# A change to a kernel

A Trainium2 kernel in Tile. Each change is traced through the code before it is run; then its result is given, and at the end why.

## The inputs

From the reference program:

~~~python
D_MODEL = 2048
BATCH = 1
SEQ = 256
DEPTH = 1
CTX_LEN = 256
GRID_W = 64
D_CONV = D_MODEL // 2
CONV_WIDTH = 31
CONV_PAD = (CONV_WIDTH - 1) // 2
D_HGRN = D_MODEL // 2
HGRN_HEAD_DIM = 128
HGRN_HEADS = D_HGRN // HGRN_HEAD_DIM
HGRN_CHUNK = 64
D_FF = 4 * D_MODEL
N_MOD = 6
EPS = 1e-6
D_IN = 5 * D_HGRN + 2 * D_CONV + 2 * D_MODEL
kernel_name = 'hybrid_conformer_hgrn2_diffusion_block'
_drawn_inputs = setup_inputs
def setup_inputs(seed: int = 0) -> dict:
    key = jax.random.key(seed)
    ks = jax.random.split(key, 24)
    f32 = jnp.float32
    def nrm(k, shape, scale):
        return jax.random.normal(k, shape, f32) * scale
    def gain(k, shape):
        return 1.0 + 0.05 * jax.random.normal(k, shape, f32)
    return {
        'x': nrm(ks[0], (BATCH, SEQ, D_MODEL), 1.0),
        'c': nrm(ks[1], (BATCH, D_MODEL), 1.0),
        'ctx': nrm(ks[2], (BATCH, CTX_LEN, D_MODEL), 1.0),
        'c_ctx': nrm(ks[3], (D_MODEL,), 1.0),
        'w_mod': nrm(ks[4], (DEPTH, D_MODEL, N_MOD * D_MODEL), 0.5 * D_MODEL ** -0.5),
        'b_mod': nrm(ks[5], (DEPTH, N_MOD * D_MODEL), 0.02),
        'norm_pre_mix': gain(ks[6], (DEPTH, D_MODEL)),
        'norm_post_mix': gain(ks[7], (DEPTH, D_MODEL)),
        'norm_pre_mlp': gain(ks[8], (DEPTH, D_MODEL)),
        'norm_post_mlp': gain(ks[9], (DEPTH, D_MODEL)),
        'w_in': nrm(ks[10], (DEPTH, D_MODEL, D_IN), D_MODEL ** -0.5),
        'conv_dw_w': nrm(ks[11], (DEPTH, CONV_WIDTH, D_CONV), CONV_WIDTH ** -0.5),
        'conv_dw_b': nrm(ks[12], (DEPTH, D_CONV), 0.02),
        'conv_ln_g': gain(ks[13], (DEPTH, D_CONV)),
        'conv_ln_b': nrm(ks[14], (DEPTH, D_CONV), 0.02),
        'conv_pw_w': nrm(ks[15], (DEPTH, D_CONV, D_MODEL), D_CONV ** -0.5),
        'hgrn_lb_logits': nrm(ks[16], (2, DEPTH + 1, D_HGRN), 0.5),
        'hgrn_norm_g': gain(ks[17], (DEPTH, D_HGRN)),
        'hgrn_out_w': nrm(ks[18], (DEPTH, D_HGRN, D_MODEL), D_HGRN ** -0.5),
        'w_out': nrm(ks[19], (DEPTH, D_MODEL, D_MODEL), D_MODEL ** -0.5),
        'mlp_w1': nrm(ks[20], (DEPTH, D_MODEL, D_FF), D_MODEL ** -0.5),
        'mlp_w2': nrm(ks[21], (DEPTH, D_FF, D_MODEL), D_FF ** -0.5),
    }
def setup_inputs(seed=0):
    import zlib
    import numpy as np
    out = dict(_drawn_inputs(seed))
    spreads = {}
    factors = {'ctx': 5.557,
     'c_ctx': 6.981,
     'norm_pre_mix': 3.022,
     'norm_post_mix': 3.584,
     'norm_pre_mlp': 3.554,
     'norm_post_mlp': 3.82,
     'conv_dw_b': 20.792,
     'conv_ln_g': 23.655,
     'conv_ln_b': 61.48,
     'hgrn_lb_logits': 6.371,
     'hgrn_norm_g': 5.442}
    for name, (base, spread) in spreads.items():
        noise = np.random.default_rng([zlib.crc32(name.encode()), seed]).standard_normal(out[name].shape)
        drawn = base * np.exp(spread * noise) if base else spread * noise
        out[name] = __import__('jax').numpy.asarray(drawn.astype(out[name].dtype))
    for name, factor in factors.items():
        out[name] = (out[name] * factor).astype(out[name].dtype)
    return out
~~~

## The kernel

This version passes the check below.

~~~python
import collections
from contextlib import ExitStack
import numpy as np
import concourse.bass as bass
import concourse.tile as tile
from concourse import mybir
F32 = mybir.dt.float32
F32R = mybir.dt.float32r
I32 = mybir.dt.int32
U8 = mybir.dt.uint8
AF = mybir.ActivationFunctionType
ALU = mybir.AluOpType
P = 128
T = 256
D = 2048
KT = D // P
DH = 1024
NH = 8
CW = 31
PAD = 15
GW = 64
ROWS = T // GW
EPS = 1e-6
TW = 1024
PAGE = 1032
NPAGE = 29
AHEAD = 3
PB = 4
LIVE = 3
_PACK = [("c", 16), ("cc", 16), ("bmod", 96), ("g_pm", 16), ("g_qm", 16), ("g_pl", 16), ("g_ql", 16),
         ("dww", 8 * CW), ("dwb", 8), ("lng", 8), ("lnb", 8), ("lbl", 32), ("hng", 8), ("ident", 128), ("sel", 2)]
_OFF = {}
_o = 0
for _n, _w in _PACK:
    _OFF[_n] = (_o, _w)
    _o += _w
NPACK = _o
LEVELS = (1, 2, 4, 8, 16, 32, 64)
class Stream:
    def __init__(self, kn):
        self.kn = kn
        self.items = []
        self.done = 0
        self.ready = collections.deque()
    def add(self, ap, paged=False):
        self.items.append((ap, None, paged))
    def add_gemv(self, ap, fn):
        self.items.append((ap, fn, False))
    def prepare(self):
        ap, fn, paged = self.items[self.done]
        self.done += 1
        kn = self.kn
        nc = kn.nc
        raw = kn.wp.tile([P, TW], F32, name="raw", tag="raw", bufs=5)
        nc.sync.dma_start(raw, ap)
        if fn is not None:
            fn(raw)
            return
        if paged:
            hi, lo = (kn.page(F32R, "wpage")[:, :TW] for i in range(2))
        else:
            hi = kn.wp.tile([P, TW], F32R, name="whi", tag="whi", bufs=AHEAD)
            lo = kn.wp.tile([P, TW], F32R, name="wlo", tag="wlo", bufs=AHEAD)
        nc.scalar.activation(out=hi, in_=raw, func=AF.Copy)
        kn.los.append(nc.vector.tensor_tensor(lo, raw, hi.bitcast(F32), op=ALU.subtract))
        self.ready.append((hi, lo))
    def next(self):
        while len(self.ready) < AHEAD and self.done < len(self.items):
            self.prepare()
        while self.done < len(self.items) and self.items[self.done][1] is not None:
            self.prepare()
        return self.ready.popleft()
class Kernel:
    def __init__(self, ctx, tc, a, out):
        self.tc = tc
        self.nc = tc.nc
        self.a = a
        self.out = out
        self.wp = ctx.enter_context(tc.tile_pool(name="wp", bufs=1))
        self.pg = ctx.enter_context(tc.tile_pool(name="pg", bufs=1))
        self.sp = ctx.enter_context(tc.tile_pool(name="sp", bufs=1))
        self.cp = ctx.enter_context(tc.tile_pool(name="cp", bufs=1))
        self.ps = ctx.enter_context(tc.tile_pool(name="ps", bufs=1, space=bass.MemoryType.PSUM))
        self.bg = collections.deque()
        self.los = []
        self.credit = 0.0
    def push(self, gen):
        self.bg.append(gen)
        return gen
    def pump(self, us):
        self.credit = max(self.credit, min(self.credit + us, 6.0))
        for gen in list(self.bg)[:LIVE]:
            while self.credit > 0:
                try:
                    if True:
                        with self.tc.issue_after(self.los[-1 - 1].ins):
                            cost = next(gen)
                    else:
                        cost = next(gen)
                except StopIteration:
                    self.bg.remove(gen)
                    break
                if cost is None:
                    break
                self.credit -= cost
    def finish(self, gen):
        while gen in self.bg:
            self.credit = 100.0
            self.pump(0.0)
        self.credit = 0.0
    def page(self, dt, name):
        return self.pg.tile([P, PAGE], dt, name=name, tag="page", bufs=NPAGE)
    def bank(self):
        return self.ps.tile([P, 512], F32, name="bank", tag="bank", bufs=8)
    def small(self, n, name):
        if n <= T:
            return self.sp.tile([P, T], F32, name=name, tag="t1", bufs=8)[:, :n]
        if n <= 512:
            return self.sp.tile([P, 512], F32, name=name, tag="t2", bufs=8)[:, :n]
        return self.page(F32, name)[:, :n]
    def at(self, pages, b, n=1):
        return pages[b // PB][:, (b % PB) * T:(b % PB + n) * T]
    def pages(self, n, dt, name):
        return [self.page(dt, f"{name}{j}") for j in range(n)]
    def split(self, src, hi, lo):
        self.nc.scalar.activation(out=hi, in_=src, func=AF.Copy)
        self.nc.vector.tensor_tensor(lo, src, hi.bitcast(F32), op=ALU.subtract)
    def mm3(self, out, w, x, first, last):
        nc = self.nc
        nc.tensor.matmul(out, w[0], x[0], start=first, stop=False)
        nc.tensor.matmul(out, w[0], x[1], start=False, stop=False)
        nc.tensor.matmul(out, w[1], x[0], start=False, stop=last)
    def mm3r(self, out, x, w, first, last):
        nc = self.nc
        nc.tensor.matmul(out, x[0], w[0], start=first, stop=False)
        nc.tensor.matmul(out, x[0], w[1], start=False, stop=False)
        nc.tensor.matmul(out, x[1], w[0], start=False, stop=last)
    def blocks(self, n, x, nk, evac, us, group=2, first=0):
        for b0 in range(first, first + n, group):
            acc = self.bank()
            for j in range(group):
                o = acc[:, j * T:(j + 1) * T]
                for h in range(nk // 8):
                    hi, lo = self.stream.next()
                    for k8 in range(8):
                        k = 8 * h + k8
                        s = slice(k8 * P, (k8 + 1) * P)
                        self.mm3(o, (hi[:, s], lo[:, s]), x(k), k == 0, k == nk - 1)
                    if h < nk // 8 - 1 or j < group - 1:
                        self.pump(us)
            evac(b0, acc)
            self.pump(us)
    def rows(self, x, nk, evac, us):
        accs = [self.bank() for _ in range(4)]
        for k in range(nk):
            hi, lo = self.stream.next()
            for b in range(8):
                s = slice(b * P, (b + 1) * P)
                self.mm3(accs[b // 2][:, (b % 2) * T:(b % 2 + 1) * T], (hi[:, s], lo[:, s]), x(k), k == 0 and b % 2 == 0, k == nk - 1 and b % 2 == 1)
            if k < nk - 1:
                self.pump(us)
        for j in range(4):
            evac(2 * j, accs[j])
        self.pump(us)
    def tokens(self, x, evac, us):
        nc = self.nc
        for g in range(2):
            accs = [self.bank() for _ in range(4)]
            for k in range(KT):
                hi, lo = self.stream.next()
                xh, xl = x(k)
                for tb in range(2):
                    ts_ = slice(tb * P, (tb + 1) * P)
                    for j in range(2):
                        self.mm3r(accs[2 * tb + j], (xh[:, ts_], xl[:, ts_]), (hi[:, j * 512:(j + 1) * 512], lo[:, j * 512:(j + 1) * 512]), k == 0, k == KT - 1)
                if k < KT - 1:
                    self.pump(us)
            for tb in range(2):
                for j in range(2):
                    evac(tb, 2 * g + j, accs[2 * tb + j])
            self.pump(us)
    def cut(self, pages, tb, c):
        return pages[2 * tb + c // 2][:, (c % 2) * 512:(c % 2 + 1) * 512]
    def squares(self, out, src):
        junk = self.small(512, "junk")
        self.nc.scalar.activation(out=junk, in_=src, func=AF.Square, accum_out=out)
    def rstd_tok(self, parts):
        r = self.cp.tile([P, 2], F32, name="rtok", tag="rtok", bufs=4)
        self.nc.vector.tensor_reduce(r, parts.rearrange("p (t n) -> p t n", t=2), axis=mybir.AxisListType.X, op=ALU.add)
        self.rstd(r, r, 1.0 / D)
        return r
    def spread(self, cols, pages):
        nc = self.nc
        for j in range(4):
            ps = self.bank()
            for i in range(4):
                dg = self.small(P, "diag")
                nc.vector.tensor_scalar(out=dg, in0=self.v["ident"], scalar1=cols[:, 4 * j + i:4 * j + i + 1], scalar2=None, op0=ALU.mult)
                nc.tensor.matmul(ps[:, i * P:(i + 1) * P], self.ones, dg, start=True, stop=True)
            nc.scalar.copy(out=pages[j // 2][:, (j % 2) * 512:(j % 2 + 1) * 512], in_=ps)
            yield 1.4
    def rstd(self, ms, out, scale):
        nc = self.nc
        nc.scalar.activation(out=out, in_=ms, func=AF.Sqrt, scale=scale, bias=self.eps)
        nc.vector.reciprocal(out=out, in_=out)
    def run(self):
        nc, a = self.nc, self.a
        pack = self.cp.tile([P, NPACK], F32, name="pack")
        nc.sync.dma_start(pack, a["pack"])
        self.v = {n: pack[:, o:o + w] for n, (o, w) in _OFF.items()}
        v = self.v
        self.ones = self.cp.tile([P, P], F32, name="ones")
        nc.vector.memset(self.ones, 1.0)
        self.mean = self.cp.tile([P, P], F32, name="mean")
        nc.vector.memset(self.mean, 1.0 / DH)
        self.eps = self.cp.tile([P, 1], F32, name="eps")
        nc.vector.memset(self.eps, EPS)
        self.vp = []
        self.modv = self.cp.tile([P, 6 * KT], F32, name="modv")
        cc = pack[:, 0:32]
        sc = self.cp.tile([P, 32], F32, name="silu_c")
        nc.scalar.activation(out=sc, in_=cc, func=AF.Sigmoid)
        nc.vector.tensor_tensor(sc, sc, cc, op=ALU.mult)
        self.sc = sc
        s4 = self.cp.tile([P, KT * 4], F32R, name="s4")
        s4v = s4.rearrange("p (k f) -> p f k", f=4)
        for i in range(2):
            self.split(sc[:, i * 16:(i + 1) * 16], s4v[:, 2 * i, :], s4v[:, 2 * i + 1, :])
        lbl = v["lbl"].rearrange("p (d l h) -> p d l h", d=2, l=2)
        self.lb = self.cp.tile([P, 16], F32, name="lb")
        self.lbm = self.cp.tile([P, 16], F32, name="lbm")
        mx = self.cp.tile([P, 16], F32, name="lb_mx")
        e2 = self.cp.tile([P, 32], F32, name="lb_e")
        e2v = e2.rearrange("p (l d h) -> p l d h", l=2, d=2)
        mxv = mx.rearrange("p (d h) -> p d h", d=2)
        nc.vector.tensor_tensor(mxv, lbl[:, :, 0, :], lbl[:, :, 1, :], op=ALU.max)
        for l in range(2):
            nc.vector.tensor_tensor(e2v[:, l], lbl[:, :, l, :], mxv, op=ALU.subtract)
        nc.scalar.activation(out=e2, in_=e2, func=AF.Exp)
        nc.vector.tensor_tensor(mx, e2[:, 0:16], e2[:, 16:32], op=ALU.add)
        nc.vector.reciprocal(out=mx, in_=mx)
        nc.vector.tensor_tensor(self.lb, e2[:, 0:16], mx, op=ALU.mult)
        nc.vector.tensor_scalar(out=self.lbm, in0=self.lb, scalar1=-1.0, scalar2=1.0, op0=ALU.mult, op1=ALU.add)
        st = self.stream = Stream(self)
        steps = []
        n = 0
        for c in range(4):
            for which in (1, 0):
                for kq in range(8):
                    steps.append((c, which, kq))
                    st.add(a["wm0"][(4 * which + c) * 8 + kq])
                    if kq % 4 == 3 and (c, which, kq) >= (1, 0, 0) and (c, -which, kq) >= (1, -1, 7):
                        steps.append(None)
                        if n % 2 == 0:
                            st.add(a["wi0"][n // 2], paged=True)
                        n += 1
        for j in range((n + 1) // 2, 8):
            st.add(a["wi0"][j])
        gem = [(i, k, h) for i in range(4) for h in range(2) for k in range(KT)]
        gq = collections.deque(gem)
        def gemv(n):
            for _ in range(n):
                if gq:
                    i, k, h = gq.popleft()
                    st.add_gemv(a["wm1"][(i * KT + k) * 2 + h], lambda raw, i=i, k=k, h=h: self.gemv(raw, i, k, h))
        def w_in(b):
            for h in range(2):
                st.add(a["wi1"][2 * b + h])
        for j in range(8, 16):
            st.add(a["wi0"][j])
            gemv(1)
        for b in range(16, 24):
            w_in(b)
            gemv(1)
        for h in range(8):
            w_in(h)
            gemv(2)
            w_in(8 + h)
            gemv(2)
        for b in [*range(40, 48), *range(32, 40), *range(24, 32), *range(48, 80)]:
            w_in(b)
            if b % 7 < 2:
                gemv(1)
        for nm in ("who", "wpw"):
            for b in range(16):
                st.add(a[nm][b])
                if b % 2 == 0:
                    gemv(1)
        for b in range(32):
            st.add(a["wo"][b])
            if b % 2 == 0 and len(gq) > 2 * KT:
                gemv(1)
        assert len(gq) == 2 * KT
        def w1(q):
            for b in range(32):
                st.add(a["w1"][q * 32 + b])
                if b % 6 == 5:
                    gemv(1)
        def w2(q):
            for b in range(32):
                st.add(a["w2"][q * 32 + b])
                if b % 6 == 5:
                    gemv(1)
        for q in range(4):
            w1(q)
            w2(q)
        assert not gq
        bc = lambda r, n: r.rearrange("p (o t) -> p o t", o=1).broadcast_to([P, n, T])
        xt = [self.pages(4, F32, "x") for i in range(2)]
        hh, hl = ([self.pages(4, F32R, "h") for i in range(2)] for j in range(2))
        r4 = self.cp.tile([P, 4], F32, name="r4")
        def norms():
            ssq = self.cp.tile([P, 8], F32, name="ssq0")
            junk = self.page(F32, "junk")[:, :TW]
            for n in range(9):
                if n < 8:
                    i, tb, h = n // 4, n // 2 % 2, n % 2
                    nc.sync.dma_start(xt[i][2 * tb + h][:, :TW], a[("x", "ctx")[i]][tb * P:(tb + 1) * P, h * TW:(h + 1) * TW])
                if n:
                    nc.scalar.activation(out=junk, in_=xt[(n - 1) // 4][(n - 1) % 4][:, :TW], func=AF.Square, accum_out=ssq[:, n - 1:n])
                yield
            nc.vector.tensor_reduce(r4, ssq.rearrange("p (t n) -> p t n", n=2), axis=mybir.AxisListType.X, op=ALU.add)
            self.rstd(r4, r4, 1.0 / D)
            yield
        def hx(i):
            return lambda k: (self.at(hh[i], k), self.at(hl[i], k))
        A = self.cp.tile([P, 2 * KT], F32, name="A")
        Av = A.rearrange("p (i k) -> p i k", i=2)
        B = self.cp.tile([P, 2 * KT], F32, name="B")
        Bv = B.rearrange("p (i k) -> p i k", i=2)
        values = self.values(0, hx)
        turn = self.turn(xt, r4, [Av[:, 0], Av[:, 1]], [Bv[:, 0], Bv[:, 1]], hh, hl)
        def modulate(ch, which, ps):
            row = self.small(512, "row")[0:4, :]
            nc.scalar.copy(out=row, in_=ps[0:4, :])
            yield
            pt = self.bank()
            for j in range(4):
                nc.tensor.matmul(pt[:, 2 * j:2 * j + 2], row[:, j * P:(j + 1) * P], v["sel"][0:4, :], start=True, stop=True)
            dst = Av if which else Bv
            ks = slice(4 * ch, 4 * ch + 4)
            bm = v["bmod"][:, which * KT + 4 * ch:which * KT + 4 * ch + 4]
            for i in range(2):
                nc.vector.tensor_tensor(dst[:, i, ks], pt[:, 0:8].rearrange("p (j i) -> p i j", i=2)[:, i], bm, op=ALU.add)
                if which:
                    nc.vector.scalar_tensor_tensor(dst[:, i, ks], dst[:, i, ks], 1.0, v["g_pm"][:, ks], op0=ALU.add, op1=ALU.mult)
            if not which:
                yield
                next(turn)
                yield
                next(turn)
        late = iter(())
        normed = norms()
        for step in steps:
            if step is None:
                next(values)
                continue
            ch, which, kq = step
            if kq == 0:
                ps = self.bank()
            if ch == 0:
                next(normed, None)
            if kq in (1, 3, 5):
                next(late, None)
            hi, lo = st.next()
            for k2 in range(2):
                k = 2 * kq + k2
                s = slice(k2 * 512, (k2 + 1) * 512)
                w = s4[:, 4 * k:4 * k + 4]
                nc.tensor.matmul(ps[0:4, :], w, hi[:, s], start=(k == 0), stop=False)
                nc.tensor.matmul(ps[0:4, :], w, lo[:, s], start=False, stop=(k == KT - 1))
            if kq == 7:
                late = modulate(ch, which, ps)
                next(late)
        next(values)
        for _ in late:
            pass
        masks = self.cp.tile([P, 7 * P], U8, name="masks")
        mi = self.page(I32, "masks_in")[:, :7 * P]
        nc.gpsimd.dma_start(mi, a["masks"])
        nc.vector.tensor_copy(masks, mi)
        self.masks = masks.rearrange("p (l t) -> p l t", l=7)
        hlat = hx(0)
        for _ in values:
            pass
        for _ in self.values(1, hx):
            pass
        self.qp = self.pages(2, F32, "q")
        def ev_q(b, acc):
            sg = self.small(512, "sg")
            nc.scalar.activation(out=sg, in_=acc, func=AF.Sigmoid)
            nc.vector.scalar_tensor_tensor(self.at(self.qp, b, 2), acc, P ** -0.5, sg, op0=ALU.mult, op1=ALU.mult)
        self.blocks(8, hlat, KT, ev_q, 1.2)
        self.on = []
        self.ended = 0
        heads = []
        for h in range(NH):
            aL, aC = self.bank(), self.bank()
            for d in range(2):
                for hf in range(2):
                    hi, lo = st.next()
                    for i, o in ((1, aC), (0, aL)):
                        for k8 in range(8):
                            k = 8 * hf + k8
                            s = slice(k8 * P, (k8 + 1) * P)
                            self.mm3(o[:, d * T:(d + 1) * T], (hi[:, s], lo[:, s]), hx(i)(k), k == 0, k == KT - 1)
                        if (d, hf, i) != (1, 1, 0):
                            self.pump(1.95)
            e = self.page(F32, "fg")
            nc.scalar.activation(out=e[:, T:3 * T], in_=aL, func=AF.Sigmoid)
            nc.scalar.activation(out=e[:, :TW].rearrange("p (i t) -> p i t", t=T)[:, 0::3, :], in_=aC.rearrange("p (d t) -> p d t", d=2), func=AF.Sigmoid)
            heads.append(self.push(self.head(h, e, self.vp[h // 4])))
            if h > 2:
                self.finish(heads[h - 3])
            self.pump(1.95)
        cgp = self.pages(2, F32, "cg")
        def ev_cg(b, acc):
            nc.scalar.activation(out=self.at(cgp, b, 2), in_=acc, func=AF.Sigmoid)
        self.blocks(8, hlat, KT, ev_cg, 1.1)
        uh = self.pages(2, F32, "uh")
        uv = self.page(F32, "uv")
        RW = GW + 2 * PAD
        uhv = []
        for u in uh:
            nc.gpsimd.memset(u[:, :2 * ROWS * RW], 0.0)
            uhv += [u[:, j * ROWS * RW:(j + 1) * ROWS * RW].rearrange("p (r w) -> p r w", r=ROWS) for j in range(2)]
        uvv = uv[:, :4 * T].rearrange("p (b t) -> p b t", b=4)
        def ev_cv(b, acc):
            sg = self.at(cgp, b, 2)
            if b < 4:
                for j in range(2):
                    nc.vector.tensor_tensor(uhv[b + j][:, :, PAD:PAD + GW], acc[:, j * T:(j + 1) * T].rearrange("p (r w) -> p r w", r=ROWS),
                                            sg[:, j * T:(j + 1) * T].rearrange("p (r w) -> p r w", r=ROWS), op=ALU.mult)
            else:
                nc.vector.tensor_tensor(uvv[:, b - 4:b - 2, :], acc.rearrange("p (b t) -> p b t", b=2), sg.rearrange("p (b t) -> p b t", b=2), op=ALU.mult)
        self.blocks(8, hlat, KT, ev_cv, 1.1)
        conv = self.push(self.conv(uhv, uvv))
        self.sg = self.pages(2, F32, "silu_g")
        def ev_g(b, acc):
            sg = self.small(512, "sg")
            nc.scalar.activation(out=sg, in_=acc, func=AF.Sigmoid)
            for j in range(2):
                s = slice(j * T, (j + 1) * T)
                nc.vector.scalar_tensor_tensor(self.at(self.sg, b + j), acc[:, s], v["hng"][:, b + j:b + j + 1], sg[:, s], op0=ALU.mult, op1=ALU.mult)
        self.blocks(8, hlat, KT, ev_g, 1.1)
        for j in range(2):
            heads.append(self.push(self.readout(j)))
        gp = [[], []]
        def ev_gate(i):
            def ev(b, acc):
                if b % PB == 0:
                    gp[i].append(self.page(F32, "gate"))
                nc.scalar.activation(out=self.at(gp[i], b, 2), in_=acc, func=AF.Sigmoid)
            return ev
        self.blocks(16, hlat, KT, ev_gate(0), 1.1)
        self.blocks(16, hlat, KT, ev_gate(1), 1.1)
        for g in heads:
            self.finish(g)
        def ev_ho(b, acc):
            y = self.at(gp[1], b, 2)
            nc.vector.tensor_tensor(y, acc, y, op=ALU.mult)
        rx = lambda k: (self.at(self.rh, k), self.at(self.rl, k))
        self.blocks(16, rx, 8, ev_ho, 1.2)
        self.finish(conv)
        zh, zl = self.pages(4, F32R, "zh"), self.pages(4, F32R, "zl")
        def ev_pw(b, acc):
            z, y = self.at(gp[0], b, 2), self.at(gp[1], b, 2)
            nc.vector.tensor_tensor(z, acc, z, op=ALU.mult)
            nc.vector.tensor_tensor(z, z, y, op=ALU.add)
            self.split(z, self.at(zh, b, 2), self.at(zl, b, 2))
        cx = lambda k: (self.at(self.ch, k), self.at(self.cl, k))
        self.blocks(16, cx, 8, ev_pw, 1.2)
        xr = self.pages(4, F32, "xr")
        for j in range(4):
            nc.gpsimd.dma_start(xr[j][:, :TW], a["x"][(j // 2) * P:(j // 2 + 1) * P, (j % 2) * TW:(j % 2 + 1) * TW])
        yp = self.pages(4, F32, "y")
        mv = self.modv.rearrange("p (i k) -> p i k", k=KT)
        gain = self.cp.tile([P, KT], F32, name="gain")
        grow = self.pages(2, F32, "gain_row")
        ssq = self.cp.tile([P, 8], F32, name="ssq")
        def add_spread(i, g):
            nc.vector.tensor_tensor(gain, mv[:, i], v[g], op=ALU.mult)
            return self.push(self.spread(gain, grow))
        spread = add_spread(2, "g_qm")
        def ev_wo(tb, c, acc):
            self.finish(spread)
            self.squares(ssq[:, 4 * tb + c:4 * tb + c + 1], acc)
            nc.vector.tensor_tensor(self.cut(yp, tb, c), acc, grow[c // 2][:, (c % 2) * 512:(c % 2 + 1) * 512], op=ALU.mult)
        zx = lambda k: (self.at(zh, k), self.at(zl, k))
        self.tokens(zx, ev_wo, 1.4)
        A2 = self.cp.tile([P, KT], F32, name="A2")
        nc.vector.scalar_tensor_tensor(A2, mv[:, 4], 1.0, v["g_pl"], op0=ALU.add, op1=ALU.mult)
        r = self.rstd_tok(ssq)
        ssq2 = self.cp.tile([P, 8], F32, name="ssq2")
        for tb in range(2):
            for c in range(4):
                x1 = self.cut(xr, tb, c)
                nc.vector.scalar_tensor_tensor(x1, self.cut(yp, tb, c), r[:, tb:tb + 1], x1, op0=ALU.mult, op1=ALU.add)
                self.squares(ssq2[:, 4 * tb + c:4 * tb + c + 1], x1)
        r = self.rstd_tok(ssq2)
        h2h, h2l = self.pages(4, F32R, "h2h"), self.pages(4, F32R, "h2l")
        turn = self.turn([xr], r, [A2], [mv[:, 3]], [h2h], [h2l])
        next(turn)
        next(turn)
        def h2_first(k):
            if k % 2 == 0:
                next(turn, None)
            return h2x(k)
        h2x = lambda k: (self.at(h2h, k), self.at(h2l, k))
        y2 = self.pages(4, F32, "y2")
        hid = {}
        def up(q):
            uh_, ul_ = [], []
            hid[q] = (uh_, ul_)
            def ev(b, acc):
                if b % PB == 0:
                    uh_.append(self.page(F32R, "hidh"))
                    ul_.append(self.page(F32R, "hidl"))
                r = self.small(512, "relu")
                nc.scalar.activation(out=r, in_=acc, func=AF.Relu)
                sq = self.small(512, "rsq")
                nc.scalar.activation(out=sq, in_=r, func=AF.Square)
                self.split(sq, self.at(uh_, b, 2), self.at(ul_, b, 2))
            self.rows(h2x if q else h2_first, KT, ev, 1.4)
            self.blocks(8, h2x, KT, ev, 1.4, first=8)
        def down(q):
            uh_, ul_ = hid[q]
            def ev(tb, c, acc):
                y = self.cut(y2, tb, c)
                if q == 0:
                    nc.scalar.copy(out=y, in_=acc)
                elif q < 3:
                    nc.vector.tensor_tensor(y, acc, y, op=ALU.add)
                else:
                    self.finish(spread)
                    s = self.small(512, "ysum")
                    nc.vector.tensor_tensor(s, acc, y, op=ALU.add)
                    self.squares(ssq[:, 4 * tb + c:4 * tb + c + 1], s)
                    nc.vector.tensor_tensor(y, s, grow[c // 2][:, (c % 2) * 512:(c % 2 + 1) * 512], op=ALU.mult)
            self.tokens(lambda k: (self.at(uh_, k), self.at(ul_, k)), ev, 1.4)
        for q in range(3):
            up(q)
            down(q)
        up(3)
        spread = add_spread(5, "g_ql")
        down(3)
        r = self.rstd_tok(ssq)
        for tb in range(2):
            for c in range(4):
                x1 = self.cut(xr, tb, c)
                nc.vector.scalar_tensor_tensor(x1, self.cut(y2, tb, c), r[:, tb:tb + 1], x1, op0=ALU.mult, op1=ALU.add)
                nc.sync.dma_start(self.out[tb * P:(tb + 1) * P, c * 512:(c + 1) * 512], x1)
    def turn(self, xs, r, A, B, hh, hl):
        nc = self.nc
        dg = self.small(2 * P * len(xs), "diag")
        for j in range(2 * len(xs)):
            nc.vector.tensor_scalar(out=dg[:, j * P:(j + 1) * P], in0=self.v["ident"], scalar1=r[:, j:j + 1], scalar2=None, op0=ALU.mult)
        for k in range(0, KT, 2):
            for i, x in enumerate(xs):
                ps = self.bank()
                for j in range(2):
                    for tb in range(2):
                        o = (k + j) % 8 * P
                        nc.tensor.matmul(ps[:, j * T + tb * P:j * T + (tb + 1) * P], x[2 * tb + k // 8][:, o:o + P], dg[:, (2 * i + tb) * P:(2 * i + tb + 1) * P],
                                         start=True, stop=True)
                t = self.small(512, "turned")
                for j in range(2):
                    nc.scalar.activation(out=t[:, j * T:(j + 1) * T], in_=ps[:, j * T:(j + 1) * T], func=AF.Identity, scale=A[i][:, k + j:k + j + 1], bias=B[i][:, k + j:k + j + 1])
                self.split(t, self.at(hh[i], k, 2), self.at(hl[i], k, 2))
            yield
    def gemv(self, raw, i, k, h):
        nc = self.nc
        if k == 0:
            self.accv = self.page(F32, "gacc")
        acc = self.accv[:, :TW]
        s = self.sc[:, k:k + 1]
        if k == 0:
            nc.vector.tensor_scalar(out=acc, in0=raw, scalar1=s, scalar2=None, op0=ALU.mult)
        else:
            nc.vector.scalar_tensor_tensor(acc, raw, s, acc, op0=ALU.mult, op1=ALU.add)
        if k == KT - 1:
            self.bg.appendleft(self.gathered(acc, (2 + i) * KT + 8 * h))
    def gathered(self, acc, o):
        yield None
        nc = self.nc
        ps = self.bank()
        for j in range(8):
            nc.tensor.matmul(ps[:, j:j + 1], acc[:, j * P:(j + 1) * P], self.ones[:, 0:1], start=True, stop=True)
        nc.vector.tensor_tensor(self.modv[:, o:o + 8], ps[:, 0:8], self.v["bmod"][:, o:o + 8], op=ALU.add)
    def values(self, ch, hx):
        nc = self.nc
        accs = [self.bank() for _ in range(4)]
        for kq in range(8):
            hi, lo = self.stream.next()
            for k2 in range(2):
                k = 2 * kq + k2
                s = slice(k2 * 512, (k2 + 1) * 512)
                for i in range(2):
                    xh, xl = hx(i)(k)
                    for tb in range(2):
                        ts_ = slice(tb * P, (tb + 1) * P)
                        o = accs[2 * i + tb]
                        nc.tensor.matmul(o, xh[:, ts_], hi[:, s], start=(k == 0), stop=False)
                        nc.tensor.matmul(o, xh[:, ts_], lo[:, s], start=False, stop=False)
                        nc.tensor.matmul(o, xl[:, ts_], hi[:, s], start=False, stop=(k == KT - 1))
                if k2 == 0:
                    yield
            if kq == 7:
                self.vp.append(self.pages(2, F32, f"v{ch}"))
                for i in range(2):
                    for tb in range(2):
                        nc.scalar.copy(out=self.vp[ch][i][:, tb * 512:(tb + 1) * 512], in_=accs[2 * i + tb])
            yield
    def head(self, h, e, vp):
        nc = self.nc
        ev = e[:, :TW].rearrange("p (i t) -> p i t", t=T)
        for d in range(2):
            s = e[:, 2 * d * T:2 * (d + 1) * T]
            nc.vector.tensor_scalar(out=s, in0=s, scalar1=self.lbm[:, 8 * d + h:8 * d + h + 1], scalar2=self.lb[:, 8 * d + h:8 * d + h + 1],
                                    op0=ALU.mult, op1=ALU.add)
        yield 0.7
        x6 = self.sp.tile([P, 6 * T], F32, name="x6", tag="x6", bufs=2)
        nc.scalar.activation(out=x6[:, 0:2 * T], in_=e[:, 0:2 * T], func=AF.Copy, scale=-1.0, bias=1.0)
        nc.scalar.activation(out=x6[:, 4 * T:6 * T], in_=e[:, 2 * T:4 * T], func=AF.Copy, scale=-1.0, bias=1.0)
        q = self.at(self.qp, h)
        nc.vector.tensor_tensor(x6[:, 2 * T:4 * T].rearrange("p (i t) -> p i t", t=T), ev[:, 2:0:-1, :],
                                q.rearrange("p (o t) -> p o t", o=1).broadcast_to([P, 2, T]), op=ALU.mult)
        ks = self.small(T, "ksum")
        nc.vector.tensor_tensor(ks, x6[:, T:2 * T], x6[:, 4 * T:5 * T], op=ALU.add)
        yield 1.0
        sc = self.small(512, "sc")
        sc4 = sc.rearrange("p (c t) -> p c t", c=4)
        def halves(o, step, n, m):
            return bass.AP(x6.tensor, x6.offset + o, [x6.ap[0], [2 * m, n // (2 * m)], [step + m, 2], [1, m]])
        for n, m in enumerate((0, 1, 2, 4, 8, 16, 32, 64, 128)):
            if 0 < m < 128:
                left = self.small(T, "left")
                nc.scalar.copy(out=left.rearrange("p (n s m) -> p n s m", s=2, m=m), in_=halves(T, 3 * T, T, m))
            yield None
            ps = self.bank()
            for b in range(2):
                if m == 0:
                    w, r = ks[:, b * P:(b + 1) * P], q[:, b * P:(b + 1) * P]
                elif m < 128:
                    w, r = left[:, b * P:(b + 1) * P], halves(2 * T + b * P, T, P, m)
                else:
                    w = x6[:, T:T + P] if b == 0 else x6[:, 4 * T + P:5 * T]
                    r = x6[:, 3 * T + P:4 * T] if b == 0 else x6[:, 2 * T:2 * T + P]
                nc.tensor.matmul(ps[:, b * P:(b + 1) * P], w, r, start=True, stop=True)
            pv = ps[:, :T].rearrange("p (b t) -> p b t", b=2)
            if m == 0:
                nc.scalar.copy(out=sc4[:, 0::3, :], in_=pv)
            elif m == 128:
                nc.scalar.copy(out=sc4[:, 1:3, :], in_=pv)
            else:
                nc.vector.copy_predicated(sc4[:, 0::3, :], self.masks[:, n - 1:n, :].broadcast_to([P, 2, P]), pv)
            if m == 0:
                continue
            lo = x6[:, 0:3 * T].rearrange("p (n w) -> p n w", w=2 * m)[:, :, 0:m]
            hi = x6[:, 3 * T:6 * T].rearrange("p (n w) -> p n w", w=2 * m)[:, :, m:2 * m]
            d = e[:, 0:4 * T].rearrange("p (n w) -> p n w", w=2 * m)
            nb = 3 * T // (2 * m)
            no = T // (2 * m)
            nc.vector.tensor_tensor(lo, lo, d[:, 0:nb, m:m + 1].broadcast_to([P, nb, m]), op=ALU.mult)
            nc.vector.tensor_tensor(hi, hi, d[:, no:no + nb, 0:1].broadcast_to([P, nb, m]), op=ALU.mult)
            if m < 128:
                nc.vector.tensor_tensor(d[:, :, 0:1], d[:, :, 0:1], d[:, :, m:m + 1], op=ALU.mult)
            yield 1.4
        yield None
        pt = self.bank()
        for j, o in enumerate((0, P, 5 * T, 5 * T + P)):
            nc.tensor.transpose(out=pt[:, j * P:(j + 1) * P], in_=x6[:, o:o + P], identity=self.v["ident"])
        kt = self.small(512, "kt")
        nc.scalar.copy(out=kt, in_=pt)
        yield None
        c = (h % 4) * P
        ps = self.bank()
        for d in range(2):
            for tb in range(2):
                nc.tensor.matmul(ps[:, d * P:(d + 1) * P], kt[:, (2 * d + tb) * P:(2 * d + tb + 1) * P],
                                 vp[1][:, tb * 512 + c:tb * 512 + c + P], start=(tb == 0), stop=(tb == 1))
        st = self.small(T, "state")
        nc.scalar.copy(out=st, in_=ps[:, 0:T])
        yield None
        po = self.bank()
        o = po[:, :T]
        for d in range(2):
            nc.tensor.matmul(o, st[:, d * P:(d + 1) * P], x6[:, (3 - d) * T:(4 - d) * T], start=(d == 0), stop=False)
        for sb in range(2):
            nc.tensor.matmul(o, vp[0][:, sb * 512 + c:sb * 512 + c + P], sc[:, sb * T:(sb + 1) * T], start=False, stop=(sb == 1))
        if h % PB == 0:
            self.on.append(self.page(F32, "o"))
        nc.scalar.copy(out=self.at(self.on, h), in_=o)
        self.ended += 1
    def readout(self, j):
        nc = self.nc
        while self.ended < 4 * (j + 1):
            yield None
        o, ms = self.on[j][:, :TW], self.page(F32, "oms")[:, :TW]
        nc.scalar.activation(out=ms, in_=o, func=AF.Square)
        yield None
        for i in range(2):
            s = ms[:, i * 512:(i + 1) * 512]
            ps = self.bank()
            nc.tensor.matmul(ps, self.ones, s, start=True, stop=True)
            nc.scalar.activation(out=s, in_=ps, func=AF.Sqrt, scale=1.0 / P, bias=self.eps)
            nc.vector.reciprocal(out=s, in_=s)
            yield 3.3
        nc.vector.tensor_tensor(o, o, ms, op=ALU.mult)
        yield 1.1
        nc.vector.tensor_tensor(o, o, self.sg[j][:, :TW], op=ALU.mult)
        yield 1.1
        if j == 0:
            self.rh, self.rl = self.pages(2, F32R, "rh"), self.pages(2, F32R, "rl")
        self.split(o, self.rh[j][:, :TW], self.rl[j][:, :TW])
        yield 1.1
    def conv(self, uhv, uvv):
        nc, v = self.nc, self.v
        y = self.pages(2, F32, "conv")
        dww = v["dww"].rearrange("p (b w) -> p b w", b=8)
        out = lambda b: self.at(y, b).rearrange("p (r w) -> p r w", r=ROWS)
        n = 0
        for w in (PAD, *(w for w in range(CW) if w != PAD)):
            for b in range(4):
                src, c = uhv[b][:, :, w:w + GW], dww[:, b, w:w + 1]
                if w == PAD:
                    nc.vector.tensor_scalar(out=out(b), in0=src, scalar1=c, scalar2=v["dwb"][:, b:b + 1], op0=ALU.mult, op1=ALU.add)
                else:
                    nc.vector.scalar_tensor_tensor(out(b), src, c, out(b), op0=ALU.mult, op1=ALU.add)
                n += 1
                if n % 4 == 0:
                    yield 1.6
        for b in range(4, 8):
            o, u = out(b), uvv[:, b - 4, :].rearrange("p (r w) -> p r w", r=ROWS)
            nc.vector.tensor_scalar(out=o, in0=u, scalar1=dww[:, b, PAD:PAD + 1], scalar2=v["dwb"][:, b:b + 1], op0=ALU.mult, op1=ALU.add)
            for dr in (-3, -2, -1, 1, 2, 3):
                r0, r1 = max(0, -dr), min(ROWS, ROWS - dr)
                nc.vector.scalar_tensor_tensor(o[:, r0:r1], u[:, r0 + dr:r1 + dr], dww[:, b, PAD + dr:PAD + dr + 1], o[:, r0:r1], op0=ALU.mult, op1=ALU.add)
            yield 1.6
        bc = lambda r: r.rearrange("p (o t) -> p o t", o=1).broadcast_to([P, PB, T])
        kt_ = lambda pg: pg[:, :TW].rearrange("p (b t) -> p b t", b=PB)
        def mean(src):
            m = self.bank()
            for j in range(2):
                red = self.small(T, "lnred")
                nc.vector.tensor_reduce(red, kt_(src[j]).rearrange("p b t -> p t b"), axis=mybir.AxisListType.X, op=ALU.add)
                nc.tensor.matmul(m[:, :T], self.mean, red, start=(j == 0), stop=(j == 1))
            return m
        m = mean(y)
        yield 2.2
        mu = self.small(T, "lnmu")
        nc.scalar.copy(out=mu, in_=m[:, :T])
        for j in range(2):
            nc.vector.tensor_tensor(kt_(y[j]), kt_(y[j]), bc(mu), op=ALU.subtract)
        yield 2.2
        sq = self.pages(2, F32, "lnsq")
        for j in range(2):
            nc.scalar.activation(out=sq[j][:, :TW], in_=y[j][:, :TW], func=AF.Square)
        m = mean(sq)
        yield 2.2
        self.rstd(m[:, :T], mu, 1.0)
        for j in range(2):
            nc.vector.tensor_tensor(kt_(y[j]), kt_(y[j]), bc(mu), op=ALU.mult)
        yield 2.2
        for b in range(8):
            o = self.at(y, b)
            nc.vector.tensor_scalar(out=o, in0=o, scalar1=v["lng"][:, b:b + 1], scalar2=v["lnb"][:, b:b + 1], op0=ALU.mult, op1=ALU.add)
        yield 1.6
        self.ch, self.cl = self.pages(2, F32R, "convh"), self.pages(2, F32R, "convl")
        for b in range(0, 8, 2):
            o, e = self.at(y, b, 2), self.at(sq, b, 2)
            nc.scalar.activation(out=e, in_=o, func=AF.Sigmoid)
            nc.vector.tensor_tensor(o, o, e, op=ALU.mult)
            self.split(o, self.at(self.ch, b, 2), self.at(self.cl, b, 2))
            yield 1.2
_IN = [("pack", (P, NPACK), F32), ("x", (T, D), F32), ("ctx", (T, D), F32), ("masks", (P, 7 * P), I32),
       ("wm0", (64, P, TW), F32), ("wm1", (128, P, TW), F32), ("wi0", (16, P, TW), F32), ("wi1", (160, P, TW), F32),
       ("wpw", (16, P, TW), F32), ("who", (16, P, TW), F32), ("wo", (32, P, TW), F32), ("w1", (128, P, TW), F32), ("w2", (128, P, TW), F32)]
def _masks():
    i = np.arange(P)
    s, t = i[:, None], i[None, :]
    out = []
    for m in LEVELS:
        out.append((s // (2 * m) == t // (2 * m)) & (s // m != t // m))
    return np.concatenate([o.astype(np.int32) for o in out], axis=1)
def kernel(x, c, ctx, c_ctx, w_mod, b_mod, norm_pre_mix, norm_post_mix, norm_pre_mlp, norm_post_mlp,
           w_in, conv_dw_w, conv_dw_b, conv_ln_g, conv_ln_b, conv_pw_w, hgrn_lb_logits, hgrn_norm_g,
           hgrn_out_w, w_out, mlp_w1, mlp_w2):
    import concourse.bacc as bacc
    from concourse.bass_utils import run_bass_kernel_spmd
    f = lambda v: np.ascontiguousarray(np.asarray(v))
    cols = lambda v: f(v).reshape(-1, P).T
    def cb(w):
        w = f(w)
        kt, n = w.shape[0] // P, w.shape[1] // P
        return w.reshape(kt // 8, 8, P, n, P).transpose(3, 0, 2, 1, 4).reshape(-1, P, TW)
    def rows(w):
        n = w.shape[0] // P
        return w.reshape(n, P, 2, TW).transpose(2, 0, 1, 3).reshape(-1, P, TW)
    def both(w):
        n = w.shape[0] // P
        return np.concatenate([w[:, :TW].reshape(n, P, TW), cb(w[:, TW:])], axis=0)
    def row(w):
        w = f(w)
        return w.reshape(8, 2, P, w.shape[1] // 512, 512).transpose(3, 0, 2, 1, 4).reshape(-1, P, TW)
    sel = np.zeros((P, 2), np.float32)
    sel[0:2, 0] = 1.0
    sel[2:4, 1] = 1.0
    parts = {
        "c": cols(c), "cc": cols(c_ctx), "bmod": cols(b_mod), "g_pm": cols(norm_pre_mix), "g_qm": cols(norm_post_mix),
        "g_pl": cols(norm_pre_mlp), "g_ql": cols(norm_post_mlp),
        "dww": f(conv_dw_w)[0].reshape(CW, 8, P).transpose(2, 1, 0).reshape(P, 8 * CW),
        "dwb": cols(conv_dw_b), "lng": cols(conv_ln_g), "lnb": cols(conv_ln_b), "lbl": cols(hgrn_lb_logits), "hng": cols(hgrn_norm_g),
        "ident": np.eye(P, dtype=np.float32), "sel": sel,
    }
    wm, wi, w1, w2 = f(w_mod)[0], f(w_in)[0], f(mlp_w1)[0], f(mlp_w2)[0]
    arrays = {
        "pack": np.concatenate([parts[n] for n, _ in _PACK], axis=1),
        "x": f(x)[0],
        "ctx": f(ctx)[0],
        "masks": _masks(),
        "wm0": row(wm[:, :2 * D]),
        "wm1": wm[:, 2 * D:].reshape(KT, P, 4, 2, TW).transpose(2, 0, 3, 1, 4).reshape(-1, P, TW),
        "wi0": row(wi[:, :DH]),
        "wi1": cb(wi[:, DH:]),
        "wpw": cb(f(conv_pw_w)[0]),
        "who": cb(f(hgrn_out_w)[0]),
        "wo": rows(f(w_out)[0]),
        "w1": np.concatenate([both(w1[:, i * D:(i + 1) * D]) for i in range(4)], axis=0),
        "w2": np.concatenate([rows(w2[i * D:(i + 1) * D]) for i in range(4)], axis=0),
    }
    arrays = {k: np.ascontiguousarray(v) for k, v in arrays.items()}
    nc = bacc.Bacc("TRN2", target_bir_lowering=False, num_devices=1)
    a = {n: nc.dram_tensor(n, s, dt, kind="ExternalInput").ap() for n, s, dt in _IN}
    out = nc.dram_tensor("out", (T, D), F32, kind="ExternalOutput").ap()
    with tile.TileContext(nc) as tc, ExitStack() as ctx_:
        Kernel(ctx_, tc, a, out).run()
    r = run_bass_kernel_spmd(nc, [arrays], core_ids=[0])
    o = np.asarray(r.results[0]["out"])
    return o.reshape(1, T, D)
~~~

## The check

Each version is built for the chip and then run in the instruction-level simulator with its race detector on. The run must end, and the outputs must be finite and agree with the reference within bounds. A version can fail by a data race, a semaphore race, a deadlock, NaN or inf, wrong values, a read of memory that it has not written, or a refusal by the build. The simulator fills memory that was never written with NaN and refuses most reads of bytes that still belong to an earlier tile. Tile gives a tile its slot at its first write; tiles of one tag take their slots in the order in which the code first writes them, while other ready work may be reordered; a deadlock over slots is found when the kernel is built.

## Change 1, to the kernel above

~~~diff
--- before.py
+++ after.py
@@ -88,7 +88,7 @@
         self.bg.append(gen)
         return gen
     def pump(self, us):
-        self.credit = max(self.credit, min(self.credit + us, 6.0))
+        self.credit = max(self.credit, min(self.credit + us, 3.0))
         for gen in list(self.bg)[:LIVE]:
             while self.credit > 0:
                 try:
~~~

### Trace

1. The single hunk is in `pump`: the ceiling on `self.credit` goes from 6.0 to 3.0. No operand, shape or semaphore line changes. What moves is the code position at which the generators in `self.bg` (heads, conv, readouts, `gathered`, `spread`) emit work, so the tags `page` (29), `x6` (2), `t1`/`t2` (8) and `bank` (8) see different lifetimes.

2. Can a step become unaffordable? The loop tests `credit > 0`, not the cost, so the 3.3 of `readout` still runs and drives credit negative. `min(credit + us, 3.0)` then raises it again. In `finish`, credit 100 survives `max(100, min(100, 3))`. No livelock arises.

3. Does `x6` (2 slots) ever hold three heads? A third head's `x6` would wait for a head that still needs later `t1` tiles, which come behind that third head's `ks`: a slot cycle. Each head yields 0.7, 1.0, None, None, then eight 1.4 levels separated by None, then three more Nones. There are 8 pumps of 1.95 per head.
 - Head 0, pushed with credit 3: pump 0 runs 0.7 and 1.0 and stops at the None with 1.3. Pump 1 does m=0. Pumps 2 to 9 do the eight levels. Pump 12 ends it.
 - Head 1 takes its `x6` at pump 8 and ends at pump 21. Head 2 takes `x6` at pump 16, after head 0 ended.

4. That run must be corrected from head 3 on, because `finish(heads[h - 3])` sets credit to 0 even when the head is already gone.
 - Pump 24: 1.95, head 2 runs a level (0.55), head 3 runs 0.7 (-0.15). Pump 25: head 3 takes `x6`; head 1 ended at 21. Head 2 ends at pump 30.
 - Pump 32 pushes head 4, which takes `x6` at 33. Head 3 ends at pump 40.
 - Pump 40 pushes head 5, `x6` at 41, just after head 3 ended. Head 4 ends at 48, and head 6 takes `x6` at 49.
 The pattern repeats every 8 pumps, with at most two live `x6`. The None stops limit progress more than the cap does, so this closes.

5. Pages in the head phase: h 16, values 4, q 2, `gacc` 1, `o` at most 2. Even four `fg` pages give 29. The two heads actually overlapping leave room. `gathered` costs nothing and stands first; credit is positive at each of these pumps, so it ends in two pumps, before the next `gemv` pair four pumps later.

6. Does a later conv overfill `page`? Heads 6 and 7 owe about 17.8 at 1.1 per pump, so they end around the close of the cg blocks. Credit then reaches 3, not 6, before `conv` is pushed. Conv totals 71.2. After pump n its budget is 3 + 1.1(n-1).
 - The 1.6 taps and vertical part end at spend 56, about pump 50, freeing `uh` and `uv`.
 - The `convh`/`convl` splits fall at n = 59 to 62, that is gate pumps 43 to 46. Gate pages start at gate pumps 4, 12, ..., 44, so six exist.
 - Live: h 8, `gacc` at most 2, `o` 2, silu_g 2, conv 2, lnsq 2, gates 6, ch/cl 4 = 28. It fits in 29. With 6.0 the splits came about three pumps earlier, also within six gates.

7. Readouts start near n = 64, both writing `oms`. Readout 0 reaches its split near n = 72 (gate pump 56, seven gates): h 8, `gacc` at most 2, `o` 2, silu_g 2, ch/cl 4, gates 7, `oms` 2, rh/rl 2 = 29, exactly full in the pessimistic case. After the split `o`, silu_g and `oms` of j=0 are free, before the eighth gate. What remains of readout 1 runs in `finish` after the last `hlat` read, when h's 8 pages can be released.

8. Are reads still behind their writers? `sg`, `uhv` and `on` are written before the generator reading them is pushed, or behind `self.ended`. `rh` and `ch` follow `finish`. `modv` for i=0..2 is gathered before `A2`. The last i=3 `gemv` comes early in `w1(3)`, and `add_spread(5, ...)` comes after `up(3)`, many positive-credit pumps later.

9. Banks: each generator evacuates its bank before its next yield, except `conv`'s `m` across one yield. `left` holds one `t1` per head, `lnmu` one more. Two heads stay below 8.

10. No arithmetic changes, and by step 8 reads are still behind their writers, so a failure would likely come from slots. The riskiest places are `x6` at head 5 (closed by head 3 ending one pump earlier) and `page` at readout 0 (closed at 29). The forecast is a pass.

Verdict before the run: it passes the check (chance of passing: 91 in 100).

### Result

The version passed the check.

## Why change 1 passed

A near version deadlocked:

~~~text
DeadlockException: Deadlock detected!
Tile x6_3960 (needed by I-3961, InstActivation from kernel.py::623) is waiting for a slot of tag 'x6' (without tag= or offset=, a tile's tag is its name) of pool 'sp' (bufs=2); all of that tag's slots are held by x6_3386, x6_3712.
Tile whi_4391 (needed by I-4393, InstActivation from kernel.py::64) is waiting for a slot of tag 'whi' (without tag= or offset=, a tile's tag is its name) of pool 'wp' (bufs=3); all of that tag's slots are held by whi_4145, whi_4217, whi_4298.
[cut]
~~~

From that version to this one:

~~~diff
--- before.py
+++ after.py
@@ -89,5 +89,5 @@
         return gen
     def pump(self, us):
-        self.credit = max(self.credit, min(self.credit + us, 1.5))
+        self.credit = max(self.credit, min(self.credit + us, 3.0))
         for gen in list(self.bg)[:LIVE]:
             while self.credit > 0:
~~~

The tag on which the near version stopped is `x6`, with `bufs=2`. A head holds its tile from the `AF.Copy` activation after `yield 0.7` to the two `po` matmuls that take `st`, which are the last to read `x6`. A new head arrives every eight pumps of 1.95. Counted by hand with the ceiling at 3.0, head 3 ends at pump 40 and head 5 first writes `x6` at pump 41. Head 4 ends at 48 and head 6 writes at 49. The line that keeps the third tile late enough is `min(self.credit + us, 3.0)`: a pump can pay for a 1.4 level of each of two heads, so both advance together.

At 1.5 the ceiling lies below one refill of 1.95. Two levels leave -1.3, the next refill reaches only 0.65, and levels slip. The same count puts head 3 still at its transposes at pump 40, with head 4 live. There credit 1.5 pays 0.7 and, with 0.8 left, lets head 5 write `x6`. The message shows that shape: `x6_3960` waits while `x6_3386` and `x6_3712` hold both slots; naming them heads 3, 4 and 5 is likely. The rule comes from the check: slots are taken at first write, and tiles of one tag are first written in code order. Head 5's `ksum`, which reads its `x6`, stands ahead of head 3's `state` in tag `t1`, and the `po` matmuls that would free head 3's `x6` need that `state`. This link through `t1` is read from the code; the printed part of the message does not name it. `whi_4391` waiting is likely a follow-on.

On a chip. No chip run of this version is shown, and a pass in the simulator leaves that open.

The trace in hindsight. The forecast was right. Step 4 decided it: applying the credit reset by `finish(heads[h - 3])`, it found head 3 ending at pump 40 and head 5 writing `x6` at 41; the recount agrees. The page total in step 7, 8 + 2 + 2 + 2 + 4 + 7 + 2 + 2 = 29, also recounts. The result settles the doubts over `x6` at head 5 and over `page` at exactly 29: neither stopped the build.

To carry over. When a change caps the work budget of interleaved generators, replay the budget pump by pump, resets included, and check that the oldest holder of a two-slot tag is emitted to its end before the third first write.
